# A change to a kernel

A Trainium2 kernel in Tile for eight cores. Each change is traced through the code before it is run; then its result is given, and at the end why.

## The inputs

From the reference program:

~~~python
D_MODEL = 1024
BATCH = 1
SEQ = 256
DEPTH = 1
HG_HEADS = 8
HG_DK = 128
HG_DV = 128
HG_WIDTH = HG_HEADS * HG_DK
HG_VWIDTH = HG_HEADS * HG_DV
HG_CHUNK = 64
NORM_EPS = 1e-5
RW_HEAD = 64
RW_HEADS = D_MODEL // RW_HEAD
RW_WIDTH = RW_HEADS * RW_HEAD
DECAY_LORA = 64
AAA_LORA = 64
MV_LORA = 32
GATE_LORA = 128
RW_LN_EPS = 64e-5
RW_SPLITS = (RW_WIDTH, RW_WIDTH, RW_WIDTH, DECAY_LORA, DECAY_LORA, AAA_LORA, GATE_LORA)
RW_COLS = 3 * RW_WIDTH + 2 * DECAY_LORA + AAA_LORA + GATE_LORA
IN_SPLITS = (HG_WIDTH, HG_WIDTH, HG_WIDTH, HG_VWIDTH, HG_VWIDTH, RW_COLS, D_MODEL, D_MODEL)
IN_COLS = 3 * HG_WIDTH + 2 * HG_VWIDTH + RW_COLS + 2 * D_MODEL
N_EXPERTS = 32
TOP_K = 4
D_EXPERT = D_MODEL
SWIGLU_ALPHA = 1.702
SWIGLU_LIMIT = 7.0
MOE_BLOCK = 256
DN_ALPHA = (2 * DEPTH) ** 0.25
DN_BETA = (8 * DEPTH) ** -0.25
kernel_name = 'hgrn2_rwkv7_gated_moe_deepnorm_encoder'
~~~

The reference program's inputs, by name, type and shape, before any split over the cores:

~~~text
x: bfloat16 [1, 256, 1024]
w_in: bfloat16 [1, 1024, 10560]
hg_lb_logits: bfloat16 [1, 1024]
hg_norm_w: bfloat16 [1, 128]
rw_mu: bfloat16 [1, 3392]
rw_w0: bfloat16 [1, 2, 1024]
rw_w_up: bfloat16 [1, 2, 64, 1024]
rw_a0: bfloat16 [1, 1024]
rw_a_up: bfloat16 [1, 64, 1024]
rw_g_up: bfloat16 [1, 128, 1024]
rw_k_k: bfloat16 [1, 1024]
rw_k_a: bfloat16 [1, 1024]
rw_r_k: bfloat16 [1, 16, 64]
rw_lnx_w: bfloat16 [1, 1024]
rw_lnx_b: bfloat16 [1, 1024]
rw_v_down: bfloat16 [0, 1024, 32]
rw_v_up: bfloat16 [0, 32, 1024]
rw_v0: bfloat16 [0, 1024]
proj_a: bfloat16 [1, 1024, 1024]
proj_b: bfloat16 [1, 1024, 1024]
w_out: bfloat16 [1, 1024, 1024]
ln1_g: bfloat16 [1, 1024]
ln1_b: bfloat16 [1, 1024]
router_w: bfloat16 [1, 1024, 32]
router_b: bfloat16 [1, 32]
moe_w1: bfloat16 [1, 32, 1024, 2048]
moe_b1: bfloat16 [1, 32, 2048]
moe_w2: bfloat16 [1, 32, 1024, 1024]
moe_b2: bfloat16 [1, 32, 1024]
ln2_g: bfloat16 [1, 1024]
ln2_b: bfloat16 [1, 1024]
~~~

## The kernel

This version passes the check below. Parts that the changes do not touch are left out, as marked.

~~~python
import numpy as np
import ml_dtypes
import concourse.bass as bass
from concourse import mybir
BF = mybir.dt.bfloat16
F32 = mybir.dt.float32
ALU = mybir.AluOpType
ACTF = mybir.ActivationFunctionType
AX = mybir.AxisListType
GROUPS = [list(range(8))]
ALPHA = 2.0 ** 0.25
CDEC = float(np.exp(-0.5))
CAP = 64
FILL = 0
OFFS = {
    1: 70656, 2: 147456, 3: 211712, 4: 65536, 5: 189152, 6: 189408, 7: 192192, 8: 84992, 9: 87040, 10: 89088,
    11: 91136, 12: 93184, 13: 95232, 14: 105472, 15: 107520, 16: 109568, 17: 111616, 18: 153280, 19: 157376,
    20: 174784, 21: 161472, 22: 181952, 23: 0, 24: 16384, 25: 32768, 26: 114688, 27: 116736, 28: 49152, 29:
    137216, 30: 196032, 31: 193216, 32: 193728, 33: 194240, 34: 194752, 35: 195264, 36: 137728, 37: 140288,
    38: 98304, 39: 177856, 40: 196288, 41: 173760, 42: 196352, 43: 197376, 44: 74752, 50: 140352, 51: 189664,
    52: 189696, 53: 189728, 54: 189760, 55: 70656, 56: 78848, 57: 102400, 58: 81920, 63: 131072, 65: 84992,
    67: 198400, 68: 192704, 69: 65536, 70: 199424, 71: 138240, 72: 200448, 73: 191168, 75: 201472, 76: 69632,
    77: 65536, 78: 71680, 79: 78848, 80: 202496, 81: 140416, 82: 191680, 83: 138752, 85: 190144, 86: 190656,
    87: 118784, 88: 113664, 89: 120832, 93: 65536, 94: 105472, 95: 122880, 96: 123904, 97: 139264, 98: 203520,
    99: 204544, 100: 205568, 101: 124928, 102: 107520, 103: 65536, 104: 81920, 105: 195776, 107: 125952, 108:
    107520, 109: 109568, 116: 139776, 118: 100864, 119: 126976, 120: 128000, 121: 98304, 125: 129024, 128:
    111616, 129: 120832, 130: 98304, 134: 100352, 135: 98304, 136: 99328, 137: 113664, 138: 130048, 139:
    132096, 140: 133120, 141: 134144, 142: 135168, 143: 125952, 144: 136192, 147: 105472, 150: 106496, 153:
    99328, 154: 100352, 155: 98304, 158: 99328, 161: 113664, 164: 105472, 165: 101888, 166: 98304, 169:
    105472, 172: 106496, 175: 99328, 176: 100352, 177: 98304, 180: 113664, 183: 125952, 186: 99328, 187:
    130048, 188: 105472, 191: 106496, 194: 98304, 195: 101888, 196: 102144, 197: 125952, 198: 105472, 199:
    113664, 204: 125952, 207: 129024, 208: 130112, 209: 98304, 212: 100352, 214: 106496, 215: 129024, 216:
    129536, 217: 100352, 218: 113664, 219: 102400, 222: 102400, 223: 103424, 227: 201472, 229: 206592, 230:
    207616, 231: 202496, 234: 208640, 239: 205568, 240: 206080, 242: 204544, 244: 209664, 245: 210688, 246:
    205056, 247: 196352, 248: 198400, 249: 98304, 253: 132096, 254: 133120, 255: 134144, 256: 114688, 257:
    184000, 258: 133120, 259: 133632, 260: 131072, 261: 132096, 263: 211904, 264: 211936, 265: 211712, 266:
    211744, 267: 199424, 268: 203520, 270: 197376, 272: 165568, 273: 165952, 274: 165696, 275: 165824, 276:
    49152, 277: 131072, 278: 165568, 279: 169664, 280: 175296, 282: 157376, 283: 196160, 284: 182976, 285:
    188096, 286: 189120, 287: 196320, 288: 153280, 289: 157376, 290: 173760, 291: 179904, 292: 196224, 293:
    185024, 294: 186048, 295: 187072, 296: 188096, 301: 181952, 303: 181952, 304: 189120, 305: 190144, 306:
    191168, 307: 192192, 308: 0, 314: 181952, 315: 189120, 316: 190144, 317: 191168, 318: 192192, 319: 16384,
    329: 181952, 330: 189120, 331: 190144, 332: 191168, 333: 65536, 335: 65536, 336: 67584, 337: 68608, 338:
    69632, 339: 70656, 340: 81920, 342: 65536, 343: 32768, 344: 82944, 348: 32768, 349: 34816, 350: 35840,
    351: 36864, 352: 200448, 354: 32768, 355: 201472, 356: 202496, 357: 203520, 358: 204544, 359: 205568, 364:
    32768, 365: 207616, 366: 206592, 367: 208640, 368: 209664, 370: 0, 371: 210688, 372: 196352, 373: 198400,
    374: 199424, 375: 197376, 377: 192192, 380: 57344, 381: 49152, 382: 0, 383: 16384, 384: 32768, 385:
    211712, 386: 61440, 387: 181952, 388: 201984, 389: 64512, 390: 67584, 396: 70656, 397: 191168, 398: 83968,
    399: 84736, 400: 85504, 402: 70656, 403: 86272, 404: 87040, 405: 87808, 406: 88576, 408: 70656, 409:
    89344, 410: 90112, 411: 90880, 412: 91648, 414: 70656, 415: 92416, 416: 93184, 417: 93952, 418: 94720,
    420: 70656, 421: 95488, 422: 96256, 423: 97024, 424: 185024, 426: 70656, 427: 81920, 428: 184000, 429:
    114688, 430: 115456, 432: 70656, 433: 116224, 434: 116992, 435: 117760, 436: 118528, 438: 70656, 439:
    119296, 440: 120064, 441: 120832, 442: 121600, 449: 182976, 453: 190144, 457: 189120, 464: 70656, 465:
    122368, 466: 123136, 467: 123904, 468: 124672, 470: 70656, 471: 125440, 472: 126208, 473: 126976, 474:
    127744, 476: 70656, 477: 128512, 478: 129280, 479: 130048, 480: 200448, 482: 70656, 483: 202496, 484:
    201216, 485: 203264, 486: 204032, 488: 70656, 489: 204800, 490: 185792, 491: 97792, 492: 98560, 494:
    70656, 495: 99328, 496: 100096, 497: 100864, 498: 101632, 500: 70656, 501: 102400, 502: 103168, 503:
    103936, 504: 104704, 506: 70656, 507: 105472, 508: 106240, 509: 107008, 510: 107776, 517: 191168, 521:
    83968, 525: 84992, 532: 70656, 533: 108544, 534: 109312, 535: 110080, 536: 110848, 538: 70656, 539:
    111616, 540: 112384, 541: 113152, 542: 113920, 544: 70656, 545: 205568, 546: 157376, 547: 158144, 548:
    158912, 550: 70656, 551: 159680, 552: 160448, 553: 153280, 554: 154048, 556: 70656, 557: 154816, 558:
    155584, 559: 156352, 560: 206336, 562: 70656, 563: 207104, 564: 207872, 565: 208640, 566: 209408, 568:
    70656, 569: 173760, 570: 174528, 571: 175296, 572: 176064, 574: 70656, 575: 176832, 576: 196320, 577:
    210176, 578: 210944, 585: 86016, 589: 87040, 593: 88064, 600: 70656, 601: 198400, 602: 199168, 603:
    186560, 604: 187328, 606: 70656, 607: 130816, 608: 131584, 609: 132352, 610: 133120, 612: 70656, 613:
    133888, 614: 134656, 615: 135424, 616: 136192, 618: 70656, 619: 136960, 620: 137728, 621: 138496, 622:
    139264, 624: 70656, 625: 140032, 626: 140800, 627: 141568, 628: 142336, 630: 70656, 631: 143104, 632:
    143872, 633: 144640, 634: 145408, 636: 70656, 637: 146176, 638: 197088, 639: 179904, 640: 180672, 642:
    70656, 643: 188096, 644: 72192, 645: 72960, 646: 73728, 653: 89088, 657: 90112, 661: 91136, 664: 199936,
    665: 211904, 666: 92160, 667: 93184, 669: 211936, 670: 82688, 671: 82720, 672: 82752, 673: 94208}
REC = None
_S8 = ("core_a", "core_b", "hbm")
def input_shard_spec():
    return {
        "rw_w0": (None, None, _S8),
        "rw_w_up": (None, None, None, _S8),
        "rw_a0": (None, _S8),
        "rw_a_up": (None, None, _S8),
        "rw_g_up": (None, None, _S8),
        "rw_k_k": (None, _S8),
        "rw_k_a": (None, _S8),
        "rw_r_k": (None, _S8, None),
        "rw_lnx_w": (None, _S8),
        "rw_lnx_b": (None, _S8),
        "proj_a": (None, None, _S8),
        "proj_b": (None, None, _S8),
        "moe_w1": (None, _S8, None, None),
        "moe_b1": (None, _S8, None),
        "moe_w2": (None, _S8, None, None),
        "moe_b2": (None, _S8, None),
    }
def _consts():
    p = np.arange(128)
    cols = {}
    cols["ident"] = np.eye(128)
    same64 = (p[:, None] // 64 == p[None, :] // 64).astype(np.float64)
    cols["J"] = same64
    cols["J64"] = same64 / 64.0
    cols["C64"] = np.eye(128) - same64 / 64.0
    cols["ones128"] = np.full((128, 128), 1.0 / 128)
    j = (p % 64)[:, None]
    t = np.arange(64)[None, :]
    c2 = np.zeros((128, 2, 2, 64))
    c2[:, 0, 0] = j < t
    c2[:, 0, 1] = j <= t
    c2[:, 1, 0] = j > t
    c2[:, 1, 1] = j >= t
    cols["C2"] = c2.reshape(128, -1)
    tt, jj = (p % 64)[:, None], np.arange(64)[None, :]
    for h in (1, 2, 4, 8, 16, 32):
        same = tt // (2 * h) == jj // (2 * h)
        fw = same & (tt % (2 * h) >= h) & (jj % (2 * h) < h)
        bw = same & (tt % (2 * h) < h) & (jj % (2 * h) >= h)
        cols[f"L{h}"] = np.stack([fw, bw], 1).reshape(128, -1)
    cols["L1T"] = cols["L1"].reshape(128, 2, 64)[:, ::-1].reshape(128, -1)
    cols["I64"] = (tt == jj).astype(np.float64)
    s, t32 = (p % 32)[:, None], np.arange(32)[None, :]
    hm = np.zeros((128, 5, 2, 32))
    for i, h in enumerate((1, 2, 4, 8)):
        same = s // (2 * h) == t32 // (2 * h)
        hm[:, i, 0] = same & (s % (2 * h) < h) & (t32 % (2 * h) >= h)
        hm[:, i, 1] = same & (s % (2 * h) >= h) & (t32 % (2 * h) < h)
    h = 16
    hm[:, 4, 0] = (s < h) & (t32 >= h)
    hm[:, 4, 1] = (s >= h) & (t32 < h)
    cols["HM"] = hm.reshape(128, -1)
    cols["HD"] = (s == t32).astype(np.float64)
    g, tl = p // 32, p % 32
    sameg = g[:, None] == g[None, :]
    cols["Ltri"] = tl[:, None] < tl[None, :]
    cols["Ones4"] = np.ones((128, 128))
    cols["Rep"] = tl[:, None] == tl[None, :]
    sel = np.zeros((128, 2, 32))
    for hh in range(2):
        for a in range(16):
            sel[a::16, hh, hh * 16 + a] = 1.0
    cols["sel"] = sel.reshape(128, -1)
    bs = np.zeros((128, 4, 64))
    for e in range(4):
        bs[e, e] = 2.0
    cols["bsel"] = bs.reshape(128, -1)
    off, parts, o = {}, [], 0
    for k, v in cols.items():
        v = np.asarray(v, np.float32)
        off[k] = (o, v.shape[1])
        o += v.shape[1]
        parts.append(v)
    gm = (p[:, None] % 32 == p[None, :] % 32).astype(np.float32) / 1024.0
    return np.concatenate(parts, 1).astype(ml_dtypes.bfloat16), off, gm
def kernel(tc, ins, outs, mkdbg=None):
# ... lines 150 to 152 left out
    def dbg(name, ap):
        if mkdbg is not None:
            d = mkdbg(name, list(ap.shape), ap.dtype)
            nc.gpsimd.dma_start(out=d[tuple(slice(None) for _ in ap.shape)], in_=ap)
# ... lines 157 to 161 left out
    NCOL = carr.shape[1]
# ... lines 163 to 165 left out
    SBP = c_sb.__enter__()
    c_ps = tc.psum_pool(name="psf", bufs=8)
    PS = c_ps.__enter__()
    uid = [0]
    def T(shape, dt):
        uid[0] += 1
        kw = {}
        if OFFS:
            kw["offset"] = OFFS[uid[0]]
        t_ = SBP.tile(list(shape), dt, name=f"t{uid[0]}", tag=f"u{uid[0]}", **kw)
        return t_ if REC is None else REC(uid[0], t_, int(np.prod(shape[1:])) * (2 if dt == BF else 4))
    def ps(shape=(128, 512), dt=F32):
        uid[0] += 1
        return PS.tile(list(shape), dt, name=f"p{uid[0]}", tag="ps")
    V, A, G, TE = nc.vector, nc.scalar, nc.gpsimd, nc.tensor
    def mm(o, lhsT, rhs, start=True, stop=True, **kw):
        return TE.matmul(o, lhsT=lhsT, rhs=rhs, start=start, stop=stop, skip_group_check=True, **kw)
    def after(i, *js):
        for j in js:
            tc.add_manual_dep(i.ins, j.ins.name, mybir.DependencyInfo(mybir.DependencyClass.NoSync, mybir.DependencyReason.DATA), reason="order")
    def after_sync(i, *js):
        for j in js:
            tc.add_manual_dep(i.ins, j.ins.name, mybir.DependencyInfo(mybir.DependencyClass.Sync, mybir.DependencyReason.DATA), reason="order")
    TANHS = []
    def tanh(*a, **k):
        i = A.activation(*a, ACTF.Tanh, **k)
        TANHS.append(i)
        return i
    LNS = []
    EXPS = []
    SCR = []
    def fill(n, *insts):
        for _ in range(n):
            f = mm(SCR[0][:, 0:512], C("ident"), z512[:])
            after(f, *insts)
    def rsqrt(dst, src, eps_ap):
        i = A.activation(dst, src, ACTF.Ln, bias=eps_ap)
        LNS.append(i)
        EXPS.append(A.activation(dst, dst, ACTF.Exp, scale=-0.5))
    def split_alpha(res):
        r = T([128, 256], F32)
        hl = T([128, 2, 256], BF)
        V.tensor_scalar(r[:], res, ALPHA, None, ALU.mult)
        V.tensor_copy(hl[:, 0], r[:])
        V.tensor_tensor(hl[:, 1], r[:], hl[:, 0], ALU.subtract)
        return hl
    def add_res(o, hl):
        mm(o, C("ident"), hl[:, 0], start=True, stop=False)
        mm(o, C("ident"), hl[:, 1], start=False, stop=False)
    w_in = ins["w_in"]
    wv = w_in[0].rearrange("(k p) n -> p k n", p=128)
    xtok = T([128, 2, 1024], BF)
    xv = ins["x"][0].rearrange("(h p) d -> p h d", p=128)
    for h in range(2):
        nc.sync.dma_start(out=xtok[:, h, :], in_=xv[:, h, :])
    cb = T([128, NCOL], BF)
    nc.scalar.dma_start(out=cb[:, 0:NC0], in_=cdram[:, 0:NC0])
    def C(k):
        o, n = coff[k]
        return cb[:, o:o + n]
    rows = T([15, 128], BF)
# ... lines 227 to 262 left out
    x1A = T([128, 8, 256], BF)
# ... lines 264 to 272 left out
    def bulk_dma(**kw):
        d = nc.sync.dma_start(**kw)
        if len(bulk) >= 3:
            after_sync(d, bulk[-3])
        after_sync(d, *gates)
        bulk.append(d)
    order = [(e, i) for e in range(4) for i in range(3)]
    def weight_stream():
        for e, i in order:
            t_ = T([128, 8, 1024], BF)
            wpieces[(e, i)] = t_
            for q in range(4):
                ks = slice(2 * q, 2 * q + 2)
                src = w1r[e][:, ks, i * 1024:(i + 1) * 1024] if i < 2 else w2r[e][:, ks, :]
                bulk_dma(out=t_[:, ks, :], in_=src)
                yield
    WS = weight_stream()
    def load(n, *gate):
        gates[:] = gate
        for _ in range(n):
            next(WS)
        gates.clear()
# ... lines 295 to 305 left out
    io = T([128, CAP], BF)
    lnv = {}
    for nm in ("ln1_g", "ln1_b", "ln2_g", "ln2_b"):
        t_ = T([128, 256], BF)
        nc.gpsimd.dma_start(out=t_[:], in_=ins[nm][0].rearrange("(g f) -> g f", g=4).unsqueeze(1).to_broadcast([4, 32, 256]))
        lnv[nm] = t_
    gm = T([128, 128], F32)
    nc.gpsimd.dma_start(out=gm[:], in_=gmdram[:, :])
    rtw = T([128, 8, 32], BF)
    nc.gpsimd.dma_start(out=rtw[:], in_=ins["router_w"][0].rearrange("(k p) n -> p k n", p=128))
    rtb = T([128, 32], BF)
    nc.gpsimd.dma_start(out=rtb[:], in_=ins["router_b"][0:1, :].partition_broadcast(128))
    b1s = T([4, 2048], BF)
    nc.gpsimd.dma_start(out=b1s[:], in_=ins["moe_b1"][0])
    b2s = T([128, 1024], BF)
    G.memset(b2s[:], 0.0)
    nc.gpsimd.dma_start(out=b2s[0:4, :], in_=ins["moe_b2"][0])
    G.iota(io[:], pattern=[[1, CAP]], base=1, channel_multiplier=0, allow_small_or_imprecise_dtypes=True)
    eps = T([128, 3], F32)
    V.memset(eps[:, 0:1], 1e-5)
    V.memset(eps[:, 1:2], 64e-5)
    V.memset(eps[:, 2:3], 0.0)
    z512 = T([128, 512], BF)
    V.memset(z512[:], 0.0)
# ... lines 330 to 335 left out
    xT = T([128, 8, 256], BF)
    for kk in range(4):
        pt = ps([128, 2, 2, 128], BF)
        for k2 in range(2):
            k = kk * 2 + k2
            for h in range(2):
                TE.transpose(pt[:, k2, h, :], xtok[:, h, k * 128:(k + 1) * 128], C("ident"))
        V.tensor_copy(xT[:, kk * 2:kk * 2 + 2, :].rearrange("p k t -> p (k t)"),
                      pt[:].rearrange("p a b c -> p (a b c)"))
    pr = ps([128, 16], BF)
    TE.transpose(pr[:, 0:15], rows[:], C("ident")[0:15, 0:15])
    prm = T([128, 16], F32)
    V.tensor_copy(prm[:, 0:15], pr[:, 0:15])
    omu = T([128, 6], F32)
    V.tensor_scalar(omu[:], prm[:, 0:6], -1.0, 1.0, ALU.mult, ALU.add)
    hmu = T([128, 6], F32)
    V.tensor_scalar(hmu[:], prm[:, 0:6], 0.5, None, ALU.mult)
    nw0 = T([128, 3], F32)
    V.tensor_scalar(nw0[:], prm[:, 6:9], 0.5, None, ALU.mult)
    oka = T([128, 1], F32)
    V.tensor_scalar(oka[:], prm[:, 10:11], -1.0, 1.0, ALU.mult, ALU.add)
    def proj(o, wt, lo=0, n=128):
        for k in range(8):
            mm(o, wt[:, k, lo:lo + n], xT[:, k, :], start=(k == 0), stop=(k == 7))
    PB = T([128, 6, 258], BF)
# ... lines 361 to 363 left out
    SH = T([128, 6, 256], BF)
    SS = T([128, 6, 256], BF)
    V.memset(PB[64:128, 5, 1:257], 0.0)
    spec = [(3, w_lora, 0, 128), (4, w_lora, 128, 128), (5, w_lora, 256, 64),
            (1, wsl["k"], 0, 128), (0, wsl["r"], 0, 128), (2, wsl["v"], 0, 128)]
    for a in range(0, 6, 2):
# ... lines 370 to 373 left out
        for b in range(2):
            sl, wt, lo, n = spec[a + b]
            src = pt[0:n, b * 256:(b + 1) * 256]
            A.copy(PB[0:n, sl, 1:257], src)
            A.activation(Q1[0:n, sl, :], src, ACTF.Copy, scale=omu[0:n, sl:sl + 1])
        for b in range(2):
            sl, wt, lo, n = spec[a + b]
            V.tensor_tensor(SS[0:n, sl, :], PB[0:n, sl, 0:256], PB[0:n, sl, 2:258], ALU.add)
            V.scalar_tensor_tensor(SH[0:n, sl, :], SS[0:n, sl, :], hmu[0:n, sl:sl + 1], Q1[0:n, sl, :],
                                   ALU.mult, ALU.add)
    SCR.append(ps())
    O = {}
    sgt = T([128, 2, 256], BF)
    def rwkv():
# ... lines 388 to 427 left out
        IX = T([128, 2, 2, 256], F32)
        CS = T([128, 2, 256], F32)
# ... lines 430 to 440 left out
        EN = T([128, 2, 2, 256], BF)
        eni = A.activation(EN[:], IX[:], ACTF.Exp, scale=-CDEC)
        EP = T([128, 2, 256], BF)
# ... lines 444 to 457 left out
        def bd(ap):
            return ap.unsqueeze(1).to_broadcast([128, 2, 256])
        AR = T([128, 2, 4, 2, 64], BF)
# ... lines 461 to 464 left out
        BT = T([128, 2, 256], BF)
        V.tensor_tensor(BT[:], bd(bv[:]), EP[:], ALU.mult)
        KT = T([128, 2, 256], BF)
# ... lines 468 to 470 left out
        ABR = T([128, 2, 2, 2, 2, 64], BF)
        AKR = T([128, 2, 2, 2, 2, 64], BF)
# ... lines 473 to 489 left out
        def tok_tr(srcs, dst, eng):
            pt = ps([128, len(srcs), 128], BF)
            for i, s in enumerate(srcs):
                TE.transpose(pt[:, i, :], s, C("ident"))
            if eng is V:
                V.tensor_copy(dst, pt[:].rearrange("p a b -> p (a b)"))
            else:
                A.copy(dst, pt[:].rearrange("p a b -> p (a b)"))
# ... lines 498 to 508 left out
        PO = [slice(0, 64), slice(64, 128)]
# ... lines 510 to 526 left out
        def ev_copy(dst):
            def f(pp, h):
                if h == 0:
                    A.copy(dst[:, h], pp)
                else:
                    V.tensor_copy(dst[:, h], pp)
            return f
        def ev_act(dst):
            def f(pp, h):
                A.copy(dst[:, h], pp)
            return f
        QS = [128, 2, 2, 2, 64]
        X = T(QS, BF)
        rounds(lambda o, po, h, d, c2: mm(o, AKR[po, h, d, c2, 0, :], Vt[po, c2, 64 * h:64 * h + 64]), ev_copy(X))
        yield
        def lmask(hh):
            m = C(f"L{hh}" if not isinstance(hh, str) else hh).rearrange("p (d x) -> p d x", d=2)
            return m.unsqueeze(2).to_broadcast([128, 2, 2, 64])
        i64 = C("I64").unsqueeze(1).unsqueeze(1).to_broadcast([128, 2, 2, 64])
        AL = {}
# ... lines 547 to 557 left out
        for hh in (2, 4, 8, 16, 32):
            yield
            Y = T(QS, BF)
            rounds(lambda o, po, h, d, c2: mm(o, AL[hh][po, h, d, c2, :], Pm[po, h, d, c2, :]), ev_copy(Y))
            Pn = T(QS, BF)
            def ev_add(dst, old):
                def f(pp, h):
                    if h == 0:
                        V.tensor_tensor(dst[:, h], pp, old[:, h], ALU.add)
                    else:
                        A.copy(dst[:, h], pp)
                return f
            def acc(o, po, h, old_ap, lhsT, rhs):
                if h == 0:
                    return [mm(o, lhsT, rhs)]
                return [mm(o, C("I64")[po], old_ap, start=True, stop=False), mm(o, lhsT, rhs, start=False, stop=True)]
# ... lines 574 to 581 left out
        W_ = T(QS, BF)
        rounds(lambda o, po, h, d, c2: mm(o, Pm[po, h, d, c2, :], X[po, h, d, c2, :]), ev_copy(U0))
        rounds(lambda o, po, h, d, c2: mm(o, Pm[po, h, d, c2, :], At[po, d, c2, 64 * h:64 * h + 64]), ev_copy(W_))
        WT = T([128, 2, 4, 64], BF)
# ... lines 586 to 594 left out
        DT = T([128, 2, 4, 128], BF)
# ... lines 596 to 616 left out
        SB = T([128, 2, 4, 128], BF)
# ... lines 618 to 637 left out
        U = T(QS, BF)
# ... lines 639 to 677 left out
    def hgrn():
# ... lines 679 to 702 left out
        FA = T([128, 2, 256], F32)
        GA = T([128, 2, 256], F32)
# ... lines 705 to 717 left out
        def diag():
            MS = T([128, 10, 2, 32], F32)
# ... lines 720 to 724 left out
            MD = T([128, 2, 32], F32)
# ... lines 726 to 728 left out
            SD = T([128, 2, 32], BF)
# ... lines 730 to 735 left out
        for li, h in enumerate((1, 2, 4, 8, 16, 32, 64, 128)):
# ... lines 737 to 741 left out
            M = T([128, 2, 256], BF)
# ... lines 743 to 769 left out
        SC = T([128, 2, 256], BF)
# ... lines 771 to 788 left out
    R_, H_ = rwkv(), hgrn()
# ... lines 790 to 806 left out
    load(8)
    b1T = T([128, 4, 2, 2, 4], F32)
    pb1 = ps([128, 2, 2, 4, 4], BF)
    for nn in range(2):
# ... lines 811 to 837 left out
    def gather(n, dst, src, pattern, how):
        inc = cc.remote_dma_broadcast_einops(dst, src, remote_sem=cc.sems[n], **{how: pattern})
        cc.wait_inc(cc.sems[n], inc, acquire=[dst])
# ... lines 841 to 865 left out
    LN_O = []
# ... lines 867 to 915 left out
    V.tensor_scalar(pen[:], lg[:], t8[:, 3:4], -1e30, ALU.is_lt, ALU.mult)
    gts = T([32, 32], F32)
    g4_ = V.scalar_tensor_tensor(gts[:], lg[:], t8[:, 0:1], pen[:], ALU.subtract, ALU.add)
    gather(4, gA[:], gts[:], "R p f -> S p R f", "repeat")
    load(9, g4_)
    touch = [t_[:] for t_ in (oaA, obA, mR, x1A, gA)]
    cc1c.__exit__(None, None, None)
    rcv = T([128, 2048], BF)
    finA = T([128, 8, 256], BF)
    cc2c = tc.collective(replica_groups=GROUPS, shared_outs=[rcv[:], finA[:]], sems=4)
    cc = cc2c.__enter__()
    pl = A.preload_act_table_set("exp_and_others")
# ... lines 928 to 944 left out
    pm1 = T([128, 8, 4], BF)
# ... lines 946 to 956 left out
    PSO = c_po.__enter__()
    def pq_(shape, tag, dt=F32, bufs=1):
        uid[0] += 1
        return PSO.tile(list(shape), dt, name=f"o{uid[0]}", tag=tag, bufs=bufs)
# ... lines 961 to 964 left out
    gsb = T([32, 8, 4], BF)
    def onehot(dst, e, src):
        return V.tensor_tensor(dst, src[:, :, e].unsqueeze(2).to_broadcast([128, 8, CAP]),
                               io[:].unsqueeze(1).to_broadcast([128, 8, CAP]), ALU.is_equal)
    def pick(rhs, n, dst):
        pgt = [pq_([128, 2, n], f"q{g}") for g in range(4)]
        for b in range(2):
            for R in range(8):
                for g in range(4):
                    gsl = slice(32 * g, 32 * g + 32)
                    mm(pgt[g][:, b], x1A[gsl, R, b * 128:(b + 1) * 128], rhs(gsl, R),
                       start=(R == 0), stop=(R == 7), tile_position=(32 * g, 0))
        return [(A.copy if g % 2 else V.tensor_copy)(dst(g), pgt[g][:]) for g in range(4)]
    def pgt_(pg, dst, onehot_, e):
        m_ = V.tensor_tensor(pg, onehot_, gsb[:, :, e].unsqueeze(2).to_broadcast([32, 8, CAP]), ALU.mult)
        for hf in range(2):
            ppt = pq_([128, 2, 8, 16], "m", BF, 2)
            for R in range(8):
                TE.transpose(ppt[64 * hf:64 * hf + 64, :, R, :], pg[:, R, :], C("ident")[0:32, 0:32])
            A.copy(dst[64 * hf:64 * hf + 64], ppt[64 * hf:64 * hf + 64])
        return m_
    bsel = C("bsel").rearrange("p (e m) -> p e m", e=4)
    def w1(e, nn, xe, wt, ac, W=CAP):
        cg = max(1, 256 // W)
        for c0 in range(0, 4, cg):
            ph = pq_([128, 2, cg, W], f"h{(nn + c0) % 2}")
            for c in range(cg):
                for par in range(2):
                    o_ = (c0 + c) * 256 + par
                    for k in range(8):
                        mm(ph[:, par, c, :], wt[:, k, o_:o_ + 255:2], xe(k), start=(k == 0), stop=(k == 7))
            hb = T([128, 2, cg, W], F32)
            V.tensor_tensor(hb[:].rearrange("p q c w -> p (q c) w"), ph[:].rearrange("p q c w -> p (q c) w"),
                            b1T[:, e, nn, :, c0:c0 + cg].rearrange("p q c -> p (q c)").unsqueeze(2).to_broadcast([128, 2 * cg, W])
                            if cg == 4 else b1T[:, e, nn, :, c0].unsqueeze(2).to_broadcast([128, 2, W]), ALU.add)
            gl = T([128, cg, W], F32)
            V.tensor_scalar(gl[:], hb[:, 0], 7.0, None, ALU.min)
            ln_ = T([128, cg, W], F32)
            V.tensor_scalar(ln_[:], hb[:, 1], 7.0, -7.0, ALU.min, ALU.max)
            sx = T([128, cg, W], F32)
            tanh(sx[:], gl[:], scale=0.851)
            u_ = T([128, cg, W], F32)
            V.scalar_tensor_tensor(u_[:], ln_[:], 1.0, gl[:], ALU.add, ALU.mult)
            V.scalar_tensor_tensor(ac[:, nn * 4 + c0:nn * 4 + c0 + cg, :], sx[:], 1.0, u_[:], ALU.add, ALU.mult)
    def w2(e, acT, wt, pgt, pout, start, stop, nh=1):
        w = 512 // nh
        ye = T([128, 512], BF)
        for i in range(nh):
            py = pq_([128, w], "m", F32, 2)
            for kk in range(8):
                for g2 in range(2):
                    mm(py[64 * g2:64 * g2 + 64, :], acT[:, kk, :], wt[:, kk, g2 * 512 + i * w:g2 * 512 + i * w + w],
                       start=(kk == 0), stop=False, tile_position=(0, 64 * g2))
            for g2 in range(2):
                mm(py[64 * g2:64 * g2 + 64, :], bsel[:, e, :], b2s[:, g2 * 512 + i * w:g2 * 512 + i * w + w],
                   start=False, stop=True, tile_position=(0, 64 * g2))
            if i:
                V.tensor_scalar(ye[:, i * w:i * w + w], py[:], 0.5, None, ALU.mult)
            else:
                A.activation(ye[:, i * w:i * w + w], py[:], ACTF.Copy, scale=0.5)
        yield
        for th in range(2):
# ... lines 1027 to 1032 left out
    ACS = [T([128, 8, CAP], BF) for _ in range(4)]
    def w1m(e, nn):
        w1(e, nn, lambda k: xeT[:, e, k // 2, k % 2, :], wpieces[(e, nn)], ACS[e])
    def new_pout():
        return [[pq_([128, 512], f"q{2 * a + b}") for b in range(2)] for a in range(2)]
# ... lines 1038 to 1059 left out
    for e in range(4):
        if e == 1:
            x1h = split_alpha(x1[:])
        if e < 3:
            i_ = pgt_(Pg[:, e + 1], PgT[:, e + 1], Pm_[0:32, e + 1], e + 1)
# ... lines 1065 to 1074 left out
    part = T([128, 2, 1024], BF)
    for th in range(2):
        for g2 in range(2):
            (A.copy if g2 else V.tensor_copy)(part[:, th, g2 * 512:(g2 + 1) * 512], pout[th][g2][:])
    with tc.If(cmv > CAP):
        NP = 256 // CAP - 1
        TANHS.clear()
        pl = A.preload_act_table_set("exp_and_others")
        pF = T([128, 2, 1024], F32)
        V.memset(pF[:], 0.0)
        fa = [T([128, 8, 1024], BF) for _ in range(3)]
        pmp = T([128, NP, 8, 4], BF)
        for p_ in range(NP):
            V.tensor_scalar(pmp[:, p_], pm1[:], -float(CAP * (p_ + 1)), None, ALU.add)
        P3 = T([128, NP, 8, CAP], BF)
        G3 = T([32, 8, CAP], BF)
        T3 = T([128, 2, 8, 16], BF)
        x3 = T([128, 4, 2, NP * CAP], BF)
        a3 = T([128, 8, NP * CAP], BF)
        for e in range(4):
# ... lines 1095 to 1107 left out
            for th in range(2):
                for g2 in range(2):
                    o_ = pF[:, th, g2 * 512:(g2 + 1) * 512]
                    V.tensor_tensor(o_, o_, pout[th][g2][:], ALU.add)
        V.tensor_tensor(part[:], part[:], pF[:], ALU.add)
        for x_ in TANHS:
            after(x_, pl)
        pl = A.preload_act_table_set("natural_log_exp_and_others")
        after(pl, *TANHS)
        touch = [t_[:] for t_ in [pm1, io, x1A, gsb, b1T, b2s, pF, pmp, P3, G3, T3, x3, a3, part, cb, x1h, rcv, finA] + fa + list(lnv.values())]
# ... lines 1118 to 1120 left out
    PS = c_ps.__enter__()
    for th in range(2):
        gather(th, rcv[:, th * 1024:(th + 1) * 1024], part[:, th, :], "R (S a) f -> S (R a) f", "rearrange")
    pz2 = ps()
    add_res(pz2[:, 0:256], x1h)
    sel = C("sel").rearrange("p (h m) -> p h m", h=2)
    for hh in range(2):
        for g in range(4):
            mm(pz2[32 * g:32 * g + 32, 0:256], sel[:, hh, :], rcv[:, hh * 1024 + g * 256:hh * 1024 + (g + 1) * 256],
               start=False, stop=(hh == 1), tile_position=(0, 32 * g))
    fin = T([128, 256], BF)
    layernorm(pz2[:, 0:256], "ln2_g", "ln2_b", [fin[:]])
    for h in range(2):
        gather(2 + h, finA[64 * h:64 * h + 64], fin[64 * h:64 * h + 64, :], "R p f -> S p R f", "repeat")
    touch = [rcv[:], finA[:]]
# ... lines 1136 to 1142 left out
~~~

## The check

Each version is built for the chip and then run in the instruction-level simulator with its race detector on. The run must end, and the outputs must be finite and agree with the reference within bounds. A version can fail by a data race, a semaphore race, a deadlock, NaN or inf, wrong values, a read of memory that it has not written, or a refusal by the build. The simulator fills memory that was never written with NaN and refuses most reads of bytes that still belong to an earlier tile. Tile gives a tile its slot at its first write; tiles of one tag take their slots in the order in which the code first writes them, while other ready work may be reordered; a deadlock over slots is found when the kernel is built.

## Change 1, to the kernel above

~~~diff
--- before.py
+++ after.py
@@ -12,61 +12,7 @@
 CDEC = float(np.exp(-0.5))
 CAP = 64
 FILL = 0
-OFFS = {
-    1: 70656, 2: 147456, 3: 211712, 4: 65536, 5: 189152, 6: 189408, 7: 192192, 8: 84992, 9: 87040, 10: 89088,
-    11: 91136, 12: 93184, 13: 95232, 14: 105472, 15: 107520, 16: 109568, 17: 111616, 18: 153280, 19: 157376,
-    20: 174784, 21: 161472, 22: 181952, 23: 0, 24: 16384, 25: 32768, 26: 114688, 27: 116736, 28: 49152, 29:
-    137216, 30: 196032, 31: 193216, 32: 193728, 33: 194240, 34: 194752, 35: 195264, 36: 137728, 37: 140288,
-    38: 98304, 39: 177856, 40: 196288, 41: 173760, 42: 196352, 43: 197376, 44: 74752, 50: 140352, 51: 189664,
-    52: 189696, 53: 189728, 54: 189760, 55: 70656, 56: 78848, 57: 102400, 58: 81920, 63: 131072, 65: 84992,
-    67: 198400, 68: 192704, 69: 65536, 70: 199424, 71: 138240, 72: 200448, 73: 191168, 75: 201472, 76: 69632,
-    77: 65536, 78: 71680, 79: 78848, 80: 202496, 81: 140416, 82: 191680, 83: 138752, 85: 190144, 86: 190656,
-    87: 118784, 88: 113664, 89: 120832, 93: 65536, 94: 105472, 95: 122880, 96: 123904, 97: 139264, 98: 203520,
-    99: 204544, 100: 205568, 101: 124928, 102: 107520, 103: 65536, 104: 81920, 105: 195776, 107: 125952, 108:
-    107520, 109: 109568, 116: 139776, 118: 100864, 119: 126976, 120: 128000, 121: 98304, 125: 129024, 128:
-    111616, 129: 120832, 130: 98304, 134: 100352, 135: 98304, 136: 99328, 137: 113664, 138: 130048, 139:
-    132096, 140: 133120, 141: 134144, 142: 135168, 143: 125952, 144: 136192, 147: 105472, 150: 106496, 153:
-    99328, 154: 100352, 155: 98304, 158: 99328, 161: 113664, 164: 105472, 165: 101888, 166: 98304, 169:
-    105472, 172: 106496, 175: 99328, 176: 100352, 177: 98304, 180: 113664, 183: 125952, 186: 99328, 187:
-    130048, 188: 105472, 191: 106496, 194: 98304, 195: 101888, 196: 102144, 197: 125952, 198: 105472, 199:
-    113664, 204: 125952, 207: 129024, 208: 130112, 209: 98304, 212: 100352, 214: 106496, 215: 129024, 216:
-    129536, 217: 100352, 218: 113664, 219: 102400, 222: 102400, 223: 103424, 227: 201472, 229: 206592, 230:
-    207616, 231: 202496, 234: 208640, 239: 205568, 240: 206080, 242: 204544, 244: 209664, 245: 210688, 246:
-    205056, 247: 196352, 248: 198400, 249: 98304, 253: 132096, 254: 133120, 255: 134144, 256: 114688, 257:
-    184000, 258: 133120, 259: 133632, 260: 131072, 261: 132096, 263: 211904, 264: 211936, 265: 211712, 266:
-    211744, 267: 199424, 268: 203520, 270: 197376, 272: 165568, 273: 165952, 274: 165696, 275: 165824, 276:
-    49152, 277: 131072, 278: 165568, 279: 169664, 280: 175296, 282: 157376, 283: 196160, 284: 182976, 285:
-    188096, 286: 189120, 287: 196320, 288: 153280, 289: 157376, 290: 173760, 291: 179904, 292: 196224, 293:
-    185024, 294: 186048, 295: 187072, 296: 188096, 301: 181952, 303: 181952, 304: 189120, 305: 190144, 306:
-    191168, 307: 192192, 308: 0, 314: 181952, 315: 189120, 316: 190144, 317: 191168, 318: 192192, 319: 16384,
-    329: 181952, 330: 189120, 331: 190144, 332: 191168, 333: 65536, 335: 65536, 336: 67584, 337: 68608, 338:
-    69632, 339: 70656, 340: 81920, 342: 65536, 343: 32768, 344: 82944, 348: 32768, 349: 34816, 350: 35840,
-    351: 36864, 352: 200448, 354: 32768, 355: 201472, 356: 202496, 357: 203520, 358: 204544, 359: 205568, 364:
-    32768, 365: 207616, 366: 206592, 367: 208640, 368: 209664, 370: 0, 371: 210688, 372: 196352, 373: 198400,
-    374: 199424, 375: 197376, 377: 192192, 380: 57344, 381: 49152, 382: 0, 383: 16384, 384: 32768, 385:
-    211712, 386: 61440, 387: 181952, 388: 201984, 389: 64512, 390: 67584, 396: 70656, 397: 191168, 398: 83968,
-    399: 84736, 400: 85504, 402: 70656, 403: 86272, 404: 87040, 405: 87808, 406: 88576, 408: 70656, 409:
-    89344, 410: 90112, 411: 90880, 412: 91648, 414: 70656, 415: 92416, 416: 93184, 417: 93952, 418: 94720,
-    420: 70656, 421: 95488, 422: 96256, 423: 97024, 424: 185024, 426: 70656, 427: 81920, 428: 184000, 429:
-    114688, 430: 115456, 432: 70656, 433: 116224, 434: 116992, 435: 117760, 436: 118528, 438: 70656, 439:
-    119296, 440: 120064, 441: 120832, 442: 121600, 449: 182976, 453: 190144, 457: 189120, 464: 70656, 465:
-    122368, 466: 123136, 467: 123904, 468: 124672, 470: 70656, 471: 125440, 472: 126208, 473: 126976, 474:
-    127744, 476: 70656, 477: 128512, 478: 129280, 479: 130048, 480: 200448, 482: 70656, 483: 202496, 484:
-    201216, 485: 203264, 486: 204032, 488: 70656, 489: 204800, 490: 185792, 491: 97792, 492: 98560, 494:
-    70656, 495: 99328, 496: 100096, 497: 100864, 498: 101632, 500: 70656, 501: 102400, 502: 103168, 503:
-    103936, 504: 104704, 506: 70656, 507: 105472, 508: 106240, 509: 107008, 510: 107776, 517: 191168, 521:
-    83968, 525: 84992, 532: 70656, 533: 108544, 534: 109312, 535: 110080, 536: 110848, 538: 70656, 539:
-    111616, 540: 112384, 541: 113152, 542: 113920, 544: 70656, 545: 205568, 546: 157376, 547: 158144, 548:
-    158912, 550: 70656, 551: 159680, 552: 160448, 553: 153280, 554: 154048, 556: 70656, 557: 154816, 558:
-    155584, 559: 156352, 560: 206336, 562: 70656, 563: 207104, 564: 207872, 565: 208640, 566: 209408, 568:
-    70656, 569: 173760, 570: 174528, 571: 175296, 572: 176064, 574: 70656, 575: 176832, 576: 196320, 577:
-    210176, 578: 210944, 585: 86016, 589: 87040, 593: 88064, 600: 70656, 601: 198400, 602: 199168, 603:
-    186560, 604: 187328, 606: 70656, 607: 130816, 608: 131584, 609: 132352, 610: 133120, 612: 70656, 613:
-    133888, 614: 134656, 615: 135424, 616: 136192, 618: 70656, 619: 136960, 620: 137728, 621: 138496, 622:
-    139264, 624: 70656, 625: 140032, 626: 140800, 627: 141568, 628: 142336, 630: 70656, 631: 143104, 632:
-    143872, 633: 144640, 634: 145408, 636: 70656, 637: 146176, 638: 197088, 639: 179904, 640: 180672, 642:
-    70656, 643: 188096, 644: 72192, 645: 72960, 646: 73728, 653: 89088, 657: 90112, 661: 91136, 664: 199936,
-    665: 211904, 666: 92160, 667: 93184, 669: 211936, 670: 82688, 671: 82720, 672: 82752, 673: 94208}
+OFFS = {}
 REC = None
 _S8 = ("core_a", "core_b", "hbm")
 def input_shard_spec():
@@ -86,7 +32,6 @@
         "moe_w1": (None, _S8, None, None),
         "moe_b1": (None, _S8, None),
         "moe_w2": (None, _S8, None, None),
-        "moe_b2": (None, _S8, None),
     }
 def _consts():
     p = np.arange(128)
@@ -134,10 +79,6 @@
         for a in range(16):
             sel[a::16, hh, hh * 16 + a] = 1.0
     cols["sel"] = sel.reshape(128, -1)
-    bs = np.zeros((128, 4, 64))
-    for e in range(4):
-        bs[e, e] = 2.0
-    cols["bsel"] = bs.reshape(128, -1)
     off, parts, o = {}, [], 0
     for k, v in cols.items():
         v = np.asarray(v, np.float32)
@@ -196,7 +137,7 @@
     SCR = []
     def fill(n, *insts):
         for _ in range(n):
-            f = mm(SCR[0][:, 0:512], C("ident"), z512[:])
+            f = mm(SCR[0][:, 0:512], z512[:, 0:128], z512[:])
             after(f, *insts)
     def rsqrt(dst, src, eps_ap):
         i = A.activation(dst, src, ACTF.Ln, bias=eps_ap)
@@ -214,6 +155,8 @@
         mm(o, C("ident"), hl[:, 1], start=False, stop=False)
     w_in = ins["w_in"]
     wv = w_in[0].rearrange("(k p) n -> p k n", p=128)
+    z512 = T([128, 512], BF)
+    V.memset(z512[:], 0.0)
     xtok = T([128, 2, 1024], BF)
     xv = ins["x"][0].rearrange("(h p) d -> p h d", p=128)
     for h in range(2):
@@ -317,22 +260,21 @@
     nc.gpsimd.dma_start(out=rtb[:], in_=ins["router_b"][0:1, :].partition_broadcast(128))
     b1s = T([4, 2048], BF)
     nc.gpsimd.dma_start(out=b1s[:], in_=ins["moe_b1"][0])
-    b2s = T([128, 1024], BF)
-    G.memset(b2s[:], 0.0)
-    nc.gpsimd.dma_start(out=b2s[0:4, :], in_=ins["moe_b2"][0])
+    b2a = T([32, 1024], BF)
+    nc.gpsimd.dma_start(out=b2a[:], in_=ins["moe_b2"][0])
     G.iota(io[:], pattern=[[1, CAP]], base=1, channel_multiplier=0, allow_small_or_imprecise_dtypes=True)
     eps = T([128, 3], F32)
     V.memset(eps[:, 0:1], 1e-5)
     V.memset(eps[:, 1:2], 64e-5)
     V.memset(eps[:, 2:3], 0.0)
-    z512 = T([128, 512], BF)
-    V.memset(z512[:], 0.0)
     tw0 = T([128, 2, 256], BF)
     V.memset(tw0[:], 0.0)
     smask = T([128, 512], BF)
     V.memset(smask[:], 1.0)
     V.memset(smask[:].rearrange("p (c t) -> p c t", t=64)[:, :, 0:1], 0.0)
     A.preload_act_table_set("exp_and_others")
+    SCR.append(ps())
+    fill(8)
     xT = T([128, 8, 256], BF)
     for kk in range(4):
         pt = ps([128, 2, 2, 128], BF)
@@ -342,18 +284,6 @@
                 TE.transpose(pt[:, k2, h, :], xtok[:, h, k * 128:(k + 1) * 128], C("ident"))
         V.tensor_copy(xT[:, kk * 2:kk * 2 + 2, :].rearrange("p k t -> p (k t)"),
                       pt[:].rearrange("p a b c -> p (a b c)"))
-    pr = ps([128, 16], BF)
-    TE.transpose(pr[:, 0:15], rows[:], C("ident")[0:15, 0:15])
-    prm = T([128, 16], F32)
-    V.tensor_copy(prm[:, 0:15], pr[:, 0:15])
-    omu = T([128, 6], F32)
-    V.tensor_scalar(omu[:], prm[:, 0:6], -1.0, 1.0, ALU.mult, ALU.add)
-    hmu = T([128, 6], F32)
-    V.tensor_scalar(hmu[:], prm[:, 0:6], 0.5, None, ALU.mult)
-    nw0 = T([128, 3], F32)
-    V.tensor_scalar(nw0[:], prm[:, 6:9], 0.5, None, ALU.mult)
-    oka = T([128, 1], F32)
-    V.tensor_scalar(oka[:], prm[:, 10:11], -1.0, 1.0, ALU.mult, ALU.add)
     def proj(o, wt, lo=0, n=128):
         for k in range(8):
             mm(o, wt[:, k, lo:lo + n], xT[:, k, :], start=(k == 0), stop=(k == 7))
@@ -364,6 +294,7 @@
     SH = T([128, 6, 256], BF)
     SS = T([128, 6, 256], BF)
     V.memset(PB[64:128, 5, 1:257], 0.0)
+    fill(4)
     spec = [(3, w_lora, 0, 128), (4, w_lora, 128, 128), (5, w_lora, 256, 64),
             (1, wsl["k"], 0, 128), (0, wsl["r"], 0, 128), (2, wsl["v"], 0, 128)]
     for a in range(0, 6, 2):
@@ -371,6 +302,19 @@
         for b in range(2):
             sl, wt, lo, n = spec[a + b]
             proj(pt[0:n, b * 256:(b + 1) * 256], wt, lo, n)
+        if a == 0:
+            pr = ps([128, 16], BF)
+            TE.transpose(pr[:, 0:15], rows[:], C("ident")[0:15, 0:15])
+            prm = T([128, 16], F32)
+            V.tensor_copy(prm[:, 0:15], pr[:, 0:15])
+            omu = T([128, 6], F32)
+            V.tensor_scalar(omu[:], prm[:, 0:6], -1.0, 1.0, ALU.mult, ALU.add)
+            hmu = T([128, 6], F32)
+            V.tensor_scalar(hmu[:], prm[:, 0:6], 0.5, None, ALU.mult)
+            nw0 = T([128, 3], F32)
+            V.tensor_scalar(nw0[:], prm[:, 6:9], 0.5, None, ALU.mult)
+            oka = T([128, 1], F32)
+            V.tensor_scalar(oka[:], prm[:, 10:11], -1.0, 1.0, ALU.mult, ALU.add)
         for b in range(2):
             sl, wt, lo, n = spec[a + b]
             src = pt[0:n, b * 256:(b + 1) * 256]
@@ -381,7 +325,6 @@
             V.tensor_tensor(SS[0:n, sl, :], PB[0:n, sl, 0:256], PB[0:n, sl, 2:258], ALU.add)
             V.scalar_tensor_tensor(SH[0:n, sl, :], SS[0:n, sl, :], hmu[0:n, sl:sl + 1], Q1[0:n, sl, :],
                                    ALU.mult, ALU.add)
-    SCR.append(ps())
     O = {}
     sgt = T([128, 2, 256], BF)
     def rwkv():
@@ -804,7 +747,7 @@
         for k in range(8):
             mm(pi[:, h, :], xT[:, k, h * 128:(h + 1) * 128], wsl["i"][:, k, :], start=(k == 0), stop=(k == 7))
     next(H_)
-    load(8)
+    load(4)
     b1T = T([128, 4, 2, 2, 4], F32)
     pb1 = ps([128, 2, 2, 4, 4], BF)
     for nn in range(2):
@@ -917,7 +860,7 @@
     gts = T([32, 32], F32)
     g4_ = V.scalar_tensor_tensor(gts[:], lg[:], t8[:, 0:1], pen[:], ALU.subtract, ALU.add)
     gather(4, gA[:], gts[:], "R p f -> S p R f", "repeat")
-    load(9, g4_)
+    load(13, g4_)
     touch = [t_[:] for t_ in (oaA, obA, mR, x1A, gA)]
     cc1c.__exit__(None, None, None)
     rcv = T([128, 2048], BF)
@@ -983,7 +926,6 @@
                 TE.transpose(ppt[64 * hf:64 * hf + 64, :, R, :], pg[:, R, :], C("ident")[0:32, 0:32])
             A.copy(dst[64 * hf:64 * hf + 64], ppt[64 * hf:64 * hf + 64])
         return m_
-    bsel = C("bsel").rearrange("p (e m) -> p e m", e=4)
     def w1(e, nn, xe, wt, ac, W=CAP):
         cg = max(1, 256 // W)
         for c0 in range(0, 4, cg):
@@ -1014,10 +956,7 @@
             for kk in range(8):
                 for g2 in range(2):
                     mm(py[64 * g2:64 * g2 + 64, :], acT[:, kk, :], wt[:, kk, g2 * 512 + i * w:g2 * 512 + i * w + w],
-                       start=(kk == 0), stop=False, tile_position=(0, 64 * g2))
-            for g2 in range(2):
-                mm(py[64 * g2:64 * g2 + 64, :], bsel[:, e, :], b2s[:, g2 * 512 + i * w:g2 * 512 + i * w + w],
-                   start=False, stop=True, tile_position=(0, 64 * g2))
+                       start=(kk == 0), stop=(kk == 7), tile_position=(0, 64 * g2))
             if i:
                 V.tensor_scalar(ye[:, i * w:i * w + w], py[:], 0.5, None, ALU.mult)
             else:
@@ -1060,6 +999,16 @@
     for e in range(4):
         if e == 1:
             x1h = split_alpha(x1[:])
+            goe = T([32, 32], F32)
+            gos = T([32, 1], F32)
+            A.activation(goe[:], gts[:], ACTF.Exp, accum_out=gos[:, 0:1])
+            V.reciprocal(gos[:], gos[:])
+            gob = T([32, 32], BF)
+            V.tensor_scalar(gob[:], goe[:], gos[:, 0:1], None, ALU.mult)
+            pgo = pq_([32, 32], "m", BF, 2)
+            TE.transpose(pgo[:], gob[:], C("ident")[0:32, 0:32])
+            goT = T([32, 32], BF)
+            V.tensor_copy(goT[:], pgo[:])
         if e < 3:
             i_ = pgt_(Pg[:, e + 1], PgT[:, e + 1], Pm_[0:32, e + 1], e + 1)
             after(i_, ev2[2])
@@ -1114,7 +1063,7 @@
             after(x_, pl)
         pl = A.preload_act_table_set("natural_log_exp_and_others")
         after(pl, *TANHS)
-        touch = [t_[:] for t_ in [pm1, io, x1A, gsb, b1T, b2s, pF, pmp, P3, G3, T3, x3, a3, part, cb, x1h, rcv, finA] + fa + list(lnv.values())]
+        touch = [t_[:] for t_ in [pm1, io, x1A, gsb, b1T, b2a, goT, pF, pmp, P3, G3, T3, x3, a3, part, cb, x1h, rcv, finA] + fa + list(lnv.values())]
     LNS.clear()
     c_po.__exit__(None, None, None)
     c_ps = tc.psum_pool(name="psl", bufs=2)
@@ -1123,6 +1072,9 @@
         gather(th, rcv[:, th * 1024:(th + 1) * 1024], part[:, th, :], "R (S a) f -> S (R a) f", "rearrange")
     pz2 = ps()
     add_res(pz2[:, 0:256], x1h)
+    for g in range(4):
+        mm(pz2[32 * g:32 * g + 32, 0:256], goT[:], b2a[:, g * 256:(g + 1) * 256], start=False, stop=False,
+           tile_position=(0, 32 * g))
     sel = C("sel").rearrange("p (h m) -> p h m", h=2)
     for hh in range(2):
         for g in range(4):
~~~

### Trace

1. The diff, hunk by hunk.
 - `OFFS = {}` replaces the table of byte offsets for SBUF tiles.
 - `moe_b2` leaves `input_shard_spec`; `bsel` leaves the constants, 256 columns.
 - `fill` takes `z512[:, 0:128]` as its stationary operand, and `z512` with its memset moves to the front.
 - `b2s` [128,1024] becomes `b2a` [32,1024], and its memset goes.
 - `SCR.append(ps())` moves before the `xT` loop, with `fill(8)` there and `fill(4)` before the projections.
 - `pr`, `prm`, `omu`, `hmu`, `nw0`, `oka` move into trip `a == 0`.
 - `load(8)` and `load(9, g4_)` become `load(4)` and `load(13, g4_)`.
 - The bias matmuls in `w2` go; `stop` becomes `kk == 7`.
 - `goe`, `gos`, `gob`, `pgo`, `goT` appear at `e == 1`; four matmuls on `pz2` use `goT` and `b2a`; `touch` is adjusted.

2. The table first. `T` reads `if OFFS: kw["offset"] = OFFS[uid[0]]`. With an empty dictionary the test is false, so no `offset` is passed and no KeyError can arise from the shifted numbering. The call is then `SBP.tile(..., tag=f"u{uid[0]}")`. `uid` rises on every call, so no two SBUF tiles share a tag. Slots are shared by tiles of one tag; unique tags therefore share none, and each tile needs its own bytes in the pool.

3. Is that a large difference? In the old table bytes were reused heavily: offset 70656 serves tiles 1, 55, 339, 396, 402, 408 and many more; offset 0 serves 23, 308, 370 and 382. The overlay existed only through the table. `SBP` is opened once and its creation is among the left-out lines, as is the close.

4. Can the demand be bounded from printed lines? `weight_stream` makes one `T([128, 8, 1024], BF)` for each (e, i) in `order`, 4 x 3 = 12 tiles. Each takes 8 x 1024 x 2 = 16384 bytes a partition, hence 12 x 16384 = 196608. The conditional block makes `fa = [T([128, 8, 1024], BF) for _ in range(3)]`, 49152 more. Together 245760 bytes. The Trainium skill's SBUF page gives 224 KiB active, 229376 bytes, and about 208 KiB usable, 212992. The sum exceeds both, by 16384 and by 32768, before `xtok`, `cb`, `xT`, `x1A`, `rcv`, `finA`, `pF` and `part` are counted.

5. Are all twelve weight tiles really made? Some `load` calls are left out. `w1m` reads `wpieces[(e, nn)]` for each expert, so the intended stream covers e = 0 to 3. Even with fewer, printed extras mount up: `xtok`, `xT`, `x1A`, `rcv`, `finA`, `b1s`, `part` are 4096 each, 28672; `pF` is 8192; `x3`, `P3`, `a3` are 3072 each, 9216. That gives 291840, without the roughly fifty w1 temporaries or either mixer. The margin is far past 5 KiB, so an exact sum is not needed. Only an allocator that overlays different tags by lifetime could escape this; nothing printed provides one, although the pool's opening lines are hidden.

6. The remaining places. Does `fill` now read initialised data? `z512` is memset by VectorE immediately after its tile call, before any `fill`; the shapes are 128 x 128 against 128 x 512, writing one 2 KiB bank. Removing `C("ident")` also removes dependence on the `cb` load.

7. PSUM slots: `psf` has 8 bufs of one tag. `SCR[0]` now takes its slot at `fill(8)`, earlier than before, and holds it. The `xT` loop then rotates through the remaining slots, each freed by its `V.tensor_copy`. At `a == 0`, `pt` is written by the projections and `pr` by a transpose after it: with `SCR[0]`, three live tiles there in code order. No circular slot wait appears.

8. `omu` is needed by `A.activation(Q1..., scale=omu[...])` in the same trip, and is made just before that loop; `hmu` comes before its use as well. `nw0` and `oka` are Python names bound on trip 0 and read later. Lines 361 to 363 are unseen; nothing printed shows `prm` used earlier.

9. Loads: 8 + 9 = 17 and 4 + 13 = 17, so the generator reaches the same piece number. The extra four wait on `g4_`, an earlier VectorE instruction in program order, so timing alone moves.

10. The bias: formerly 2.0 x b2 times 0.5, weighted by the gates through `pgt`. Now `goe = exp(gts)`, where non-selected entries hold about -1e30 and become 0; the sum is at least 1, so the reciprocal is finite. `goT` is expert by token [32, 32], and `b2a` [32, 1024] holds all 32 rows once the input is unsharded. For g = 0, 1, 3 the outputs are partitions 0:32, 32:64, 96:128, with columns 0:256, 256:512, 768:1024 of the bias. This matches the `sel` matmuls' layout. K is 32 from partition 0, so the row tile 0 position is legal.

11. Accumulation: `add_res` opens all four quadrants with start=True, the new matmuls add with start=False, and `sel` closes. In `w2` the last trip is kk = 7 for each column half, now marked stop. `pgo` is a bf16 transpose in tag "m" with bufs 2, evacuated by VectorE into SBUF, so it releases its slot. No `b2s` or `bsel` reader remains in the printed code.

12. Forecast. The new arithmetic closes on slots, operands and first writes. The fault met first is allocation: with every tile on its own tag and no offsets, the printed tiles alone ask for more than a partition holds, on every schedule, so the build should refuse for lack of space. The doubt left is the hidden opening of the pool.

Verdict before the run: the build refuses it (chance of passing: 13 in 100).

### Result

The version was refused by the build.

~~~text
ValueError: Not enough space for pool "all" with 722.84375 kb per partition, max_allocated=0 in MemoryType.SB. There was 207.8740234375 kb per partition left
Pool allocated at kernel.py:107
~~~

## Trying a fix

Steps 2 to 4 found this fault. The pool "all" is `SBP`: `OFFS = {}` gives every tag its own bytes, 722.84375 kb per partition in sum, against 207.8740234375 kb left. The repair must supply the byte overlay again, keyed to the changed `uid` order.

~~~diff
--- before.py
+++ after.py
@@ -13,5 +13,69 @@
 CAP = 64
 FILL = 0
-OFFS = {}
+OFFS = {
+    1: 70656, 2: 147456, 3: 211712, 4: 65536, 5: 189152, 6: 189408, 7: 192192, 8: 84992, 9: 87040, 10: 89088,
+    11: 91136, 12: 93184, 13: 95232, 14: 105472, 15: 107520, 16: 109568, 17: 111616, 18: 153280, 19: 157376,
+    20: 174784, 21: 161472, 22: 181952, 23: 0, 24: 16384, 25: 32768, 26: 114688, 27: 116736, 28: 49152, 29:
+    137216, 30: 196032, 31: 193216, 32: 193728, 33: 194240, 34: 194752, 35: 195264, 36: 137728, 37: 140288,
+    38: 98304, 39: 177856, 40: 196288, 41: 173760, 42: 196352, 43: 197376, 44: 74752, 50: 140352, 51: 189664,
+    52: 189696, 53: 189728, 54: 189760, 55: 70656, 56: 78848, 57: 102400, 58: 81920, 63: 131072, 65: 84992,
+    67: 198400, 68: 192704, 69: 65536, 70: 199424, 71: 138240, 72: 200448, 73: 191168, 75: 201472, 76: 69632,
+    77: 65536, 78: 71680, 79: 78848, 80: 202496, 81: 140416, 82: 191680, 83: 138752, 85: 190144, 86: 190656,
+    87: 118784, 88: 113664, 89: 120832, 93: 65536, 94: 105472, 95: 122880, 96: 123904, 97: 139264, 98: 203520,
+    99: 204544, 100: 205568, 101: 124928, 102: 107520, 103: 65536, 104: 81920, 105: 195776, 107: 125952, 108:
+    107520, 109: 109568, 116: 139776, 118: 100864, 119: 126976, 120: 128000, 121: 98304, 125: 129024, 128:
+    111616, 129: 120832, 130: 98304, 134: 100352, 135: 98304, 136: 99328, 137: 113664, 138: 130048, 139:
+    132096, 140: 133120, 141: 134144, 142: 135168, 143: 125952, 144: 136192, 147: 105472, 150: 106496, 153:
+    99328, 154: 100352, 155: 98304, 158: 99328, 161: 113664, 164: 105472, 165: 101888, 166: 98304, 169:
+    105472, 172: 106496, 175: 99328, 176: 100352, 177: 98304, 180: 113664, 183: 125952, 186: 99328, 187:
+    130048, 188: 105472, 191: 106496, 194: 98304, 195: 101888, 196: 102144, 197: 125952, 198: 105472, 199:
+    113664, 204: 125952, 207: 129024, 208: 130112, 209: 98304, 212: 100352, 214: 106496, 215: 129024, 216:
+    129536, 217: 100352, 218: 113664, 219: 102400, 222: 102400, 223: 103424, 227: 201472, 229: 206592, 230:
+    207616, 231: 202496, 234: 208640, 239: 205568, 240: 206080, 242: 204544, 244: 209664, 245: 210688, 246:
+    205056, 247: 196352, 248: 198400, 249: 98304, 253: 132096, 254: 133120, 255: 134144, 256: 114688, 257:
+    184000, 258: 133120, 259: 133632, 260: 131072, 261: 132096, 263: 211904, 264: 211936, 265: 211712, 266:
+    211744, 267: 199424, 268: 203520, 270: 197376, 272: 165568, 273: 165952, 274: 165696, 275: 165824, 276:
+    49152, 277: 131072, 278: 165568, 279: 169664, 280: 175296, 282: 157376, 283: 196160, 284: 182976, 285:
+    188096, 286: 189120, 287: 196320, 288: 153280, 289: 157376, 290: 173760, 291: 179904, 292: 196224, 293:
+    185024, 294: 186048, 295: 187072, 296: 188096, 301: 181952, 303: 181952, 304: 189120, 305: 190144, 306:
+    191168, 307: 192192, 308: 0, 314: 181952, 315: 189120, 316: 190144, 317: 191168, 318: 192192, 319: 16384,
+    329: 181952, 330: 189120, 331: 190144, 332: 191168, 333: 65536, 335: 65536, 336: 67584, 337: 68608, 338:
+    69632, 339: 70656, 340: 81920, 342: 65536, 343: 32768, 344: 82944, 348: 32768, 349: 34816, 350: 35840,
+    351: 36864, 352: 200448, 354: 32768, 355: 201472, 356: 202496, 357: 203520, 358: 204544, 359: 205568, 364:
+    32768, 365: 207616, 366: 206592, 367: 208640, 368: 209664, 370: 0, 371: 210688, 372: 196352, 373: 198400,
+    374: 199424, 375: 197376, 377: 192192, 380: 57344, 381: 49152, 382: 0, 383: 16384, 384: 32768, 385:
+    211712, 386: 61440, 387: 181952, 388: 201984, 389: 64512, 390: 67584, 396: 70656, 397: 191168, 398: 83968,
+    399: 84736, 400: 85504, 402: 70656, 403: 86272, 404: 87040, 405: 87808, 406: 88576, 408: 70656, 409:
+    89344, 410: 90112, 411: 90880, 412: 91648, 414: 70656, 415: 92416, 416: 93184, 417: 93952, 418: 94720,
+    420: 70656, 421: 95488, 422: 96256, 423: 97024, 424: 185024, 426: 70656, 427: 81920, 428: 184000, 429:
+    114688, 430: 115456, 432: 70656, 433: 116224, 434: 116992, 435: 117760, 436: 118528, 438: 70656, 439:
+    119296, 440: 120064, 441: 120832, 442: 121600, 449: 182976, 453: 190144, 457: 189120, 464: 70656, 465:
+    122368, 466: 123136, 467: 123904, 468: 124672, 470: 70656, 471: 125440, 472: 126208, 473: 126976, 474:
+    127744, 476: 70656, 477: 128512, 478: 129280, 479: 130048, 480: 200448, 482: 70656, 483: 202496, 484:
+    201216, 485: 203264, 486: 204032, 488: 70656, 489: 204800, 490: 185792, 491: 97792, 492: 98560, 494:
+    70656, 495: 99328, 496: 100096, 497: 100864, 498: 101632, 500: 70656, 501: 102400, 502: 103168, 503:
+    103936, 504: 104704, 506: 70656, 507: 105472, 508: 106240, 509: 107008, 510: 107776, 517: 191168, 521:
+    83968, 525: 84992, 532: 70656, 533: 108544, 534: 109312, 535: 110080, 536: 110848, 538: 70656, 539:
+    111616, 540: 112384, 541: 113152, 542: 113920, 544: 70656, 545: 205568, 546: 157376, 547: 158144, 548:
+    158912, 550: 70656, 551: 159680, 552: 160448, 553: 153280, 554: 154048, 556: 70656, 557: 154816, 558:
+    155584, 559: 156352, 560: 206336, 562: 70656, 563: 207104, 564: 207872, 565: 208640, 566: 209408, 568:
+    70656, 569: 173760, 570: 174528, 571: 175296, 572: 176064, 574: 70656, 575: 176832, 576: 196320, 577:
+    210176, 578: 210944, 585: 86016, 589: 87040, 593: 88064, 600: 70656, 601: 198400, 602: 199168, 603:
+    186560, 604: 187328, 606: 70656, 607: 130816, 608: 131584, 609: 132352, 610: 133120, 612: 70656, 613:
+    133888, 614: 134656, 615: 135424, 616: 136192, 618: 70656, 619: 136960, 620: 137728, 621: 138496, 622:
+    139264, 624: 70656, 625: 140032, 626: 140800, 627: 141568, 628: 142336, 630: 70656, 631: 143104, 632:
+    143872, 633: 144640, 634: 145408, 636: 70656, 637: 146176, 638: 197088, 639: 179904, 640: 180672, 642:
+    70656, 643: 188096, 644: 72192, 645: 72960, 646: 73728, 653: 89088, 657: 90112, 661: 91136, 664: 199936,
+    665: 211904, 666: 92160, 667: 93184, 669: 211936, 670: 82688, 671: 82720, 672: 82752, 673: 94208}
+def _renumber(u):
+    moved = {41: 1, 44: 45, 104: 248, 249: 255, 256: 275}
+    if u in moved:
+        return moved[u]
+    for end, shift in ((41, 1), (44, 0), (55, 6), (59, -5), (104, 0), (276, -1), (345, 0)):
+        if u < end:
+            return u + shift
+    return u + 5
+OFFS = {_renumber(u): a for u, a in OFFS.items()}
+OFFS.update({274: 152768, 345: 152896, 346: 153024, 347: 153056, 349: 153120})
 REC = None
 _S8 = ("core_a", "core_b", "hbm")
~~~

The old offsets return under new numbers, so the extent stays 211968 bytes. Delayed weight tiles keep their bytes with shorter lives. Dropping `bsel` frees 512 bytes behind `cb`; 416 hold `gts`, `goe`, `gos`, `gob` and `goT`, so `gts`, now read at `e == 1`, no longer lies under `rcv`. The risk is the numbering through left-out lines, inferred from sizes and gaps, and a second fault in the new softmax or PSUM order that the refusal hid. Chance of passing: 79 in 100.

The patched version passed the check.

The run confirms that an overlay by offset makes pool "all" fit and that bias path, loads and reordering pass with it; the patched version was not run on a chip. It cures the fault and gives up no part of the change but the empty table. The renumbering was inferred through left-out lines, and no run tested the new place of `gts` alone. Other unused bytes, from 211968 up to the limit, could hold the five small tiles.

## Why change 1 failed

Without `offset=`, tiles share slots only within one tag, and `T` gives each call a tag of its own, `tag=f"u{uid[0]}"`. The first half is Tile's tag rule, the second the code. Before the change the table protected these `T` lines: it laid tiles whose lives do not overlap on the same bytes, so the pool had to hold its furthest extent and not the sum of its tiles.

On a chip. The build refuses this version, so no program exists and nothing reaches a chip.

The trace in hindsight. The forecast was right, and steps 2 to 5 decided it. Step 5's "roughly fifty w1 temporaries" is too low: `w1` makes five SBUF tiles a pass, with one pass a call at `W=CAP` but four at the 192 columns of `a3`, where `cg` is 1, so the conditional block adds many more; that only widens the shortage. Steps 3, 5 and 12 left the hidden opening of the pool as a doubt; the message settles it, since the pool was sized without overlay. The patched version keeps the reordering, the loads and the bias path of steps 6 to 11, which found no fault there. With a table back, the moved loads of step 9 shift tile numbers too, and the read of `gts` in step 10 lengthens that tile's life past the opening of the collective whose `shared_outs` name `rcv`, which the old table laid on its bytes.

To carry over. When a change empties or renumbers a table of explicit SBUF offsets, check whether tiles with unique tags still overlay; if not, add up all their bytes against what a partition has left.
